# A change to a kernel

A Trainium2 kernel in raw Bass. Each change is traced through the code before it is run; then its result is given, and at the end why.

## The inputs

From the reference program:

~~~python
D_MODEL = 2048
BATCH = 1
SEQ = 256
DEPTH = 1
DA_HEADS = 4
DA_HD = 64
DA_W = DA_HEADS * 2 * DA_HD
SW_HEADS = 8
SW_KV = 2
SW_HD = 64
WINDOW = 128
SW_QW = SW_HEADS * SW_HD
SW_KW = SW_KV * SW_HD
MB_HEADS = 8
MB_HD = 64
MB_W = MB_HEADS * MB_HD
MB_BLOCK = 256
MB_TOPK = 3
MB_CHUNK = 32
Q_BLOCK = 128
N_BUCKETS = 32
MAX_DIST = 128
N_ATT_HEADS = DA_HEADS + SW_HEADS + MB_HEADS
N_BRANCH = 3
IN_W = 3 * DA_W + SW_QW + 2 * SW_KW + 3 * MB_W + N_BRANCH * D_MODEL
D_FF = 5632
CONV_W = 3
EPS = 1e-6
DEPTH_2 = 2
SB_HEADS = 8
SB_HEAD_DIM = 128
SB_WIDTH = SB_HEADS * SB_HEAD_DIM
POOL_WINDOWS = (2, 4, 8, 16)
POOL_GROUPS = len(POOL_WINDOWS)
POOL_WIDTH = D_MODEL - SB_WIDTH
POOL_GROUP_DIM = POOL_WIDTH // POOL_GROUPS
MIX_WIDTH = SB_WIDTH + POOL_WIDTH
EVEN_IN = 4 * SB_WIDTH + 2 * POOL_WIDTH
BLOCK_Q = 128
RWKV_HEAD_DIM = 64
RWKV_HEADS = D_MODEL // RWKV_HEAD_DIM
DECAY_LORA = 96
ICLR_LORA = 96
GN_EPS = 64e-5
L2_EPS = 1e-12
LN_EPS = 1e-5
N_EVEN = (DEPTH_2 + 1) // 2
def setup_inputs(seed=0):
    out = dict(first_inputs(seed))
    for name, value in second_inputs(seed + 1).items():
        if name != "x":
            out[name + "_2"] = value
    return out
def setup_inputs(seed=0):
    import zlib
    import numpy as np
    out = dict(_drawn_inputs(seed))
    spreads = {}
    factors = {'diff_subln_g': 3.129,
     'sinks': 5.254,
     'post_mix_g': 2.949,
     'pre_ffn_g': 3.091,
     'post_ffn_g': 4.315,
     'conv_b': 2.994,
     'od_w1_2': 8.0,
     'od_w2_2': 8.0,
     'od_a0_2': 7.562,
     'od_k_k_2': 23.03,
     'od_k_a_2': 4.981,
     'od_gn_w_2': 6.75,
     'od_gn_b_2': 25.304}
    for name, (base, spread) in spreads.items():
        noise = np.random.default_rng([zlib.crc32(name.encode()), seed]).standard_normal(out[name].shape)
        drawn = base * np.exp(spread * noise) if base else spread * noise
        out[name] = __import__('jax').numpy.asarray(drawn.astype(out[name].dtype))
    for name, factor in factors.items():
        out[name] = (out[name] * factor).astype(out[name].dtype)
    return out
~~~

## The kernel

This version passes the check below. Parts that the changes do not touch are left out, as marked.

~~~python
import math
from contextlib import ExitStack
import numpy as np
import concourse.bass as bass
from concourse import mybir
F32 = mybir.dt.float32
F32R = mybir.dt.float32r
ALU = mybir.AluOpType
ACT = mybir.ActivationFunctionType
AX = mybir.AxisListType
D = 2048
KT = D // 128
S = 256
D_FF = 5632
FT_TILES = D_FF // 128
PANEL = 512
# ... lines 17 to 26 left out
def bucket_rows():
# ... lines 28 to 35 left out
    rows = np.zeros((128, 384), np.float32)
    rows[bucket, i] = 1.0
    rows[:32, dist < 0] = 0.0
    rows[32] = dist < 0
    rows[33] = dist >= 128
    return rows
def constant_tables():
# ... lines 43 to 48 left out
    t = {"ident": eye, "flip": flip, "buckets": bucket_rows(), "marks": marks}
# ... lines 50 to 82 left out
class Job:
    def __init__(self, name, weights, panels, chunks, stationary, looped):
        self.name, self.panels, self.chunks = name, panels, chunks
# ... lines 86 to 88 left out
        self.g0 = self.p0 = 0
    def place(self, g0, p0):
        self.g0, self.p0 = g0, p0
        return g0 + self.panels * self.chunks, p0 + self.panels
def build(nc, a, segments="ABCD"):
# ... lines 94 to 101 left out
    def sem(name):
        if name not in semaphores:
            semaphores[name] = ctx.enter_context(nc.semaphore(name))
        return semaphores[name]
# ... lines 106 to 110 left out
    raw = [at(f"raw{i}", [128, 4, PANEL], F32, 8 * i) for i in range(4)]
    wh = [at(f"w_high{i}", [128, 2, PANEL], F32R, 32 + 4 * i) for i in range(4)]
    wl = [at(f"w_low{i}", [128, 2, PANEL], F32R, 48 + 4 * i) for i in range(4)]
    AHEAD = 3
    X = at("X", [128, 2, D], F32, 64)
    ident = at("ident", [128, 128], F32, 80)
# ... lines 117 to 123 left out
    PS = [ctx.enter_context(nc.psum_tensor(f"bank{i}", [128, 512], F32)) for i in range(8)]
    jobs = []
    plan = {}
    def add_job(name, weights, panels, chunks, stationary, looped):
        j = Job(name, weights, panels, chunks, stationary, looped)
        g, p = (jobs[-1].g0 + jobs[-1].panels * jobs[-1].chunks,
                jobs[-1].p0 + jobs[-1].panels) if jobs else (0, 0)
        j.place(g, p)
        jobs.append(j)
        plan[name] = j
    def kview(w):
        return w.rearrange("(k p) n -> p k n", p=128)
    def chunk_of(g):
        for j in jobs:
            if g < j.g0 + j.panels * j.chunks:
                return j, (g - j.g0) // j.chunks, (g - j.g0) % j.chunks
        return None, 0, 0
    def width_of(g):
        j, p, _ = chunk_of(g)
        return 0 if j is None else j.weights(p)[3]
    def load_weights(sp):
        for j in jobs:
            def one(p, g, c, wait=True, slot=0):
# ... lines 147 to 149 left out
                sp.dma_start(raw[slot][:, :, 0:width],
                             w[:, k0 + 4 * c:k0 + 4 * c + 4, bass.ds(col, width)]
                             ).then_inc(sem(f"raw_loaded{slot}"), 16)
            if not j.looped:
                for p in range(j.panels):
                    for c in range(j.chunks):
# ... lines 156 to 158 left out
                        g = j.g0 + p * j.chunks + c
                        one(p, g, c, g >= 4, g % 4)
            else:
                first = 0
                if j.g0 == 0:
                    for p in range(j.looped):
                        for c in range(j.chunks):
                            g = p * j.chunks + c
                            one((0, p), g, c, g >= 4, g % 4)
                    first = 1
                with sp.Fori(first, j.panels // j.looped) as i:
                    for q in range(j.looped):
                        for c in range(j.chunks):
                            n = q * j.chunks + c
                            one(i * j.looped + q if j.looped == 1 else (i, q),
                                i * (j.looped * j.chunks) + (j.g0 + n), c, True, n % 4)
    def split_high(act, u, n, width, first_uses):
# ... lines 176 to 178 left out
        if not (isinstance(u, int) and u < 4):
            act.wait_ge(sem("w_used"), u - 3)
        act.activation(wh[n % 4][:, :, 0:width], raw_half, ACT.Copy).then_inc(sem("w_high_made"), 1)
# ... lines 182 to 186 left out
    def split_units(eng, high, j, first, count, i=None):
        for m in range(first + AHEAD, first + AHEAD + count):
            n = 2 * j.g0 + m
            if i is None:
                w = width_of(n // 2)
                if not w or n == 2 * plan["odd_out"].g0 + AHEAD:
# ... lines 193 to 197 left out
            else:
                per = j.looped * j.chunks
                last = j.g0 + (j.panels // j.looped - 1) * per + m // 2
                if not width_of(last):
                    raise ValueError("a looped job cannot end the stream")
                if high:
                    split_high(eng, i * (2 * per) + n, n, PANEL, i * (4 * per) + 16 * (n // 8 + 1))
                else:
                    split_low(eng, i * (2 * per) + n, n, PANEL)
    def splits(eng, high, j, g_rel, count, i=None):
        split_units(eng, high, j, 2 * g_rel, 2 * count, i)
    def split_early(eng, high):
        n = 2 * plan["odd_out"].g0 + AHEAD
        if high:
            split_high(eng, n, n, PANEL, 16 * (n // 8 + 1))
        else:
            split_low(eng, n, n, PANEL)
    def splits_begin(eng, high):
        for n in range(AHEAD):
            if high:
# ... lines 218 to 224 stand in the diff
        pe.wait_ge(sem("acc_free"), P + 1)
        for c in range(j.chunks):
            hi, lo, k0 = j.stationary(p_static, c)
            for half in range(2):
                n = (2 * (j.g0 + (p_static if isinstance(p_static, int) else p_static[1]) * j.chunks + c) + half) % 4
                pe.wait_ge(sem("w_low_made"), g * 2 + (2 * c + half + 1))
                for k in (2 * half, 2 * half + 1):
                    if ready is not None:
                        ready(c, k)
                    for t in range(2):
                        xh = hi[:, k0 + k, 128 * t:128 * t + 128]
                        xl = lo[:, k0 + k, 128 * t:128 * t + 128]
                        b = acc[t][:, 0:width]
                        pe.matmul(b, xh, wh[n][:, k % 2, 0:width], start=(c == 0 and k == 0), stop=False)
                        pe.matmul(b, xh, wl[n][:, k % 2, 0:width], start=False, stop=False)
# ... lines 240 to 245 stand in the diff
        if free is not None:
            free()
# ... lines 248 to 258 stand in the diff
        if ready_first is not None:
            ready_first(None, None)
        with pe.Fori(0, j.panels // j.looped) as i:
# ... lines 262 to 268 stand in the diff
                    splits(act, True, j, c, 1)
# ... lines 270 to 276 stand in the diff
        per = j.looped * j.chunks
        with act.Fori(0, j.panels // j.looped) as i:
            for q in range(j.looped):
                splits(act, True, j, q * j.chunks, j.chunks, i)
                evacuate(act, j, (i, q), i * per + (j.g0 + (q + 1) * j.chunks),
                         lambda t: out((i, q), t), None if free is None else lambda: free((i, q)))
                if post:
                    post((i, q))
    def run_vec(vec, j, post=None, each=None):
        if not j.looped:
            for p in range(j.panels):
                for c in range(p * j.chunks, (p + 1) * j.chunks):
                    splits(vec, False, j, c, 1)
                    if each:
                        each(c)
                if post:
                    post(p)
            return
        with vec.Fori(0, j.panels // j.looped) as i:
            for q in range(j.looped):
                splits(vec, False, j, q * j.chunks, j.chunks, i)
                if post:
                    post((i, q))
    def panel_number(j, p):
        return j.p0 + p if isinstance(p, int) else p[0] * j.looped + (j.p0 + p[1])
    def panel_index(j, p):
        return p if isinstance(p, int) else p[0] * j.looped + p[1]
    class Turn:
        count = high = 0
        def __init__(self, tiles, split):
            self.tiles, self.split = tiles, split
            self.first, self.first_high = Turn.count, Turn.high
# ... lines 309 to 311 left out
    def turn_pe(pe, turn, src, ready):
        for n in range(turn.tiles // 2):
            m = turn.first + n
            ready(n)
            if m >= 4:
                pe.wait_ge(sem("turned_read"), m - 3)
            for k in range(2):
                for t in range(2):
                    tr = pe.transpose(PS[4 + m % 4][:, 256 * k + 128 * t:256 * k + 128 * t + 128],
                                      src(2 * n + k, t), ident[:, :])
            tr.then_inc(sem("turned"), 1)
    def turn_high(act, turn, out, scale=None):
        for n in range(turn.tiles // 2):
            m = turn.first + n
            act.wait_ge(sem("turned"), m + 1)
            bank = PS[4 + m % 4]
            if scale is None or scale(2 * n) is None:
                act.activation(out[:, 2 * n:2 * n + 2, :], bank[:, :], ACT.Copy
                               ).then_inc(sem("x_high_made"), 1)
            else:
                act.activation(out[:, 2 * n, :], bank[:, 0:256], ACT.Copy, scale=scale(2 * n))
                act.activation(out[:, 2 * n + 1, :], bank[:, 256:512], ACT.Copy,
                               scale=scale(2 * n + 1)).then_inc(sem("x_high_made"), 1)
    def turn_low(vec, turn, hi, lo, scale=None):
        for n in range(turn.tiles // 2):
            m = turn.first + n
            vec.wait_ge(sem("x_high_made"), turn.first_high + n + 1)
            bank = PS[4 + m % 4]
            if scale is None or scale(2 * n) is None:
                vec.tensor_tensor(lo[:, 2 * n:2 * n + 2, :],
                                  bank[:, :].rearrange("p (k s) -> p k s", k=2),
                                  hi[:, 2 * n:2 * n + 2, :].bitcast(F32), ALU.subtract
                                  ).then_inc(sem("turned_read"), 1)
            else:
# ... lines 346 to 350 left out
                op.then_inc(sem("turned_read"), 1)
    def turned_ready(pe, turn):
        def ready(c, k):
            if c is None:
                pe.wait_ge(sem("turned_read"), turn.first + turn.tiles // 2)
            elif k % 2 == 0:
                pe.wait_ge(sem("turned_read"), turn.first + 2 * c + k // 2 + 1)
        return ready
    class Root:
        count = 0
        def __init__(self, col, width, n, eps):
            self.at = slice(col, col + width)
            self.n, self.eps = n, eps
            self.first = Root.count
# ... lines 365 to 369 left out
    def root_act(act, r):
        act.wait_ge(sem("mean_made"), r.first + 1)
        act.activation(stat[:, r.at], stat[:, r.at], ACT.Sqrt).then_inc(sem("root_made"), 1)
    def root_vec_2(vec, r):
        vec.wait_ge(sem("root_made"), r.first + 1)
        vec.reciprocal(stat[:, r.at], stat[:, r.at]).then_inc(sem("inverse_made"), 1)
        vec.wait_ge(sem("inverse_made"), r.first + 1)
    def square_sums(act, src, cols, junk, ready):
        ready()
# ... lines 379 to 389 left out
    def start_act(act):
        act.dma_start(X[:, :, :], XR).then_inc(sem("x_loaded"), 16)
        act.dma_start(ident[:, :], table("ident")).then_inc(sem("start_loaded"), 16)
        for n, (name, rows) in enumerate((("pre_mix_g", 16), ("pre_ffn_g", 16))):
# ... lines 394 to 402 left out
    def start_pe(pe):
        pe.wait_ge(sem("start_loaded"), 16 * 8)
        pe.transpose(PS[4][:, 0:128], vec_in[:, :], ident[:, :])
        for i in range(4):
            tr = pe.transpose(PS[5][:, 88 * i:88 * i + 88], conv_in[:, i, :], ident[0:88, 0:88])
        tr.then_inc(sem("gains_turned"), 1)
        pe.wait_ge(sem("gains_ready"), 1)
    def start_vec(vec):
        vec.memset(small[:, :], 0.0).then_inc(sem("acc_free"), 2)
# ... lines 412 to 421 left out
    PR = [at(f"a_probs{i}", [128, 384], F32, PH + 92 + 1.5 * i) for i in range(2)]
# ... lines 423 to 436 left out
    BR = [at(f"a_branch{i}", [128, 2, PANEL], F32, PH + 104 + 4 * i) for i in range(2)]
    BG = [at(f"a_gate_bias{i}", [128, PANEL], F32, PH + 112 + 2 * i) for i in range(2)]
# ... lines 439 to 446 left out
    if "A" in segments:
        w_in_v = kview(a["w_in"][0])
        add_job("qkv", lambda p: (w_in_v, 0, PANEL * p, PANEL if p < 7 else 256), 8, 4,
                lambda p, c: (xh, xl, 4 * c), 0)
        add_job("gates", lambda p: (w_in_v, 0, ((p if isinstance(p, int) else p[0] * 2 + p[1]) * PANEL) + GATES, PANEL),
                12, 4, lambda p, c: (xh, xl, 4 * c), 2)
        w_branch = [kview(a[n][0]) for n in ("w_oa", "w_ob", "w_oc")]
        add_job("branches", lambda p: (w_branch[p % 3], 0, PANEL * (p // 3), PANEL), 12, 1,
                lambda p, c: (yh, yl, 4 * (p % 3)), 0)
        w_out_v = kview(a["w_out"][0])
        add_job("mix_out", lambda p: (w_out_v, 0, PANEL * p, PANEL), 4, 4,
# ... lines 458 to 472 left out
    def a_pool(gp):
# ... lines 474 to 484 left out
        for h in range(20):
            if h >= 4:
                gp.wait_ge(sem("scores"), last_use[h - 4] + 1)
            for q, (c, w) in enumerate(((0, 128), (128, 256))):
                src = bass.AP(tensor=bias_rows.tensor, offset=384 * h + 128 * (1 - q), ap=[[1, 128], [1, w]])
# ... lines 490 to 492 left out
        for p in range(12):
            if p >= 2:
                gp.wait_ge(sem("gate_biased"), p - 1)
            gp.dma_start(BG[p % 2][:, :], a["b_gate"][0, PANEL * p:PANEL * p + PANEL].partition_broadcast(128)
# ... lines 497 to 504 left out
    def a_pe(pe):
        turn_pe(pe, TA_h, lambda k, t: XN[:, t, 128 * k:128 * k + 128], lambda n: pe.wait_ge(sem("x_normed"), 1))
# ... lines 507 to 509 left out
        run_pe(pe, plan["qkv"], turned_ready(pe, TA_h))
        jq = plan["qkv"]
        def ft_ready(n):
            pe.wait_ge(sem("acc_free"), jq.p0 + jq.panels + 2)
            if n == 6:
                pe.wait_ge(sem("k_swapped"), 1)
        turn_pe(pe, TA_f, ft_source, ft_ready)
        for i in range(len(U) + 2):
            if i < len(U):
# ... lines 519 to 521 left out
                if i == 0:
                    pe.wait_ge(sem("turned_read"), TA_f.first + 11)
# ... lines 524 to 531 left out
            if 1 <= i <= len(U):
# ... lines 533 to 536 left out
                for b in range(3):
                    tr = pe.transpose(PS[6 + n % 2][:, 128 * b:128 * b + 128], PR[n % 2][:, 128 * b:128 * b + 128],
                                      ident[:, :])
                tr.then_inc(sem("probs_transposed"), 1)
# ... lines 541 to 554 left out
        turn_pe(pe, TA_y, lambda k, t: PJ[:, t, (128 * k if k < 8 else 512 + 128 * k):(128 * k if k < 8 else 512 + 128 * k) + 128],
                y_ready)
        run_pe(pe, plan["gates"])
        run_pe(pe, plan["branches"], lambda c, k: pe.wait_ge(sem("turned_read"), TA_y.first + 6) if k == 0 else None)
        turn_pe(pe, TA_m, lambda k, t: MX[:, t, 128 * k:128 * k + 128],
                lambda n: pe.wait_ge(sem("mix_made"), 3 * (n // 2 + 1)))
        run_pe(pe, plan["mix_out"], turned_ready(pe, TA_m))
    def a_act(act):
# ... lines 563 to 568 left out
        run_act(act, plan["qkv"], lambda p, t: PJ[:, t, PANEL * p:PANEL * p + (PANEL if p < 7 else 256)])
        for i in range(len(U) + 1):
# ... lines 571 to 584 left out
            if i >= 1:
# ... lines 586 to 589 left out
                act.activation(PT[n % 2][:, :], PS[6 + n % 2][:, 0:384], ACT.Copy).then_inc(sem("probs_turned"), 1)
# ... lines 591 to 599 left out
        run_act(act, plan["gates"], lambda p, t: GA[:, t, bass.ds((p[0] * 2 + p[1]) * PANEL, PANEL)])
        jb = plan["branches"]
        def gate(p):
            n, b = p // 3, p % 3
            col = b * D + n * PANEL
            act.wait_ge(sem("gate_biased"), 12)
            act.activation(GA[:, :, col:col + PANEL], GA[:, :, col:col + PANEL], ACT.Sigmoid)
            if p >= 2:
                act.wait_ge(sem("mix_made"), p - 1)
        run_act(act, jb, lambda p, t: BR[p % 2][:, t, :], free=gate)
        turn_high(act, TA_m, mh)
        run_act(act, plan["mix_out"], lambda p, t: YA[:, t, PANEL * p:PANEL * p + PANEL])
        square_sums(act, lambda t: YA[:, t, :], 10, JK,
                    lambda: act.wait_ge(sem("acc_free"), plan["mix_out"].p0 + 4 + 2))
# ... lines 614 to 619 left out
    def a_vec(vec):
# ... lines 621 to 636 left out
        vec.scalar_tensor_tensor(out=small[:, 37:38], in0=small[:, 35:36], scalar=-0.2, in1=small[:, 34:35],
                                 op0=ALU.add, op1=ALU.subtract).then_inc(sem("a_vec"), 1)
        vec.wait_ge(sem("a_vec"), 2)
        run_vec(vec, plan["qkv"])
        jq = plan["qkv"]
        vec.wait_ge(sem("acc_free"), jq.p0 + jq.panels + 2)
        vec.tensor_copy(KS[:, :, 0:64], PJ[:, :, 2112:2176])
        vec.tensor_copy(KS[:, :, 64:128], PJ[:, :, 2048:2112]).then_inc(sem("k_swapped"), 1)
        for n in range(11):
            vec.wait_ge(sem("turned"), TA_f.first + n + 1)
            q = n in (0, 1, 4, 5, 7, 8)
            m = TA_f.first + n
            vec.tensor_scalar(FT[:, 2 * n:2 * n + 2, :], PS[4 + m % 4][:, :].rearrange("p (k s) -> p k s", k=2),
                              0.125 if q else 1.0, None, ALU.mult).then_inc(sem("turned_read"), 1)
# ... lines 651 to 700 left out
        def bias(p):
            P = panel_number(jg, p)
            vec.wait_ge(sem("acc_free"), P + 3)
            i, q = p
            vec.wait_ge(sem(f"gate_bias_loaded{q}"), i * 16 + 16)
            g = GA[:, :, bass.ds((i * 2 + q) * PANEL, PANEL)]
            vec.tensor_tensor(g, g, BG[q][:, :].unsqueeze(1).to_broadcast([128, 2, PANEL]), ALU.add
                              ).then_inc(sem("gate_biased"), 1)
        run_vec(vec, jg, bias)
        jb = plan["branches"]
        def mix(p):
            n, b = p // 3, p % 3
            vec.wait_ge(sem("acc_free"), jb.p0 + p + 3)
            g = GA[:, :, b * D + n * PANEL:b * D + n * PANEL + PANEL]
            m = MX[:, :, n * PANEL:n * PANEL + PANEL]
# ... lines 716 to 722 left out
        run_vec(vec, jb, mix)
        turn_low(vec, TA_m, mh, ml)
        run_vec(vec, plan["mix_out"])
# ... lines 726 to 746 left out
    UP = [at(f"b_up{q}", [128, 2, PANEL], F32, 64 + 4 * q) for q in range(2)]
# ... lines 748 to 753 left out
    if "B" in segments:
        w_up_v, w_down_v = kview(a["w_up"][0]), kview(a["w_down"][0])
        add_job("up", lambda p: (w_up_v, 0, p[0] * PANEL + D_FF * p[1] if not isinstance(p, int) else 0, PANEL),
                22, 4, lambda p, c: (bh, bl, 4 * c), 2)
        add_job("down", lambda p: (w_down_v, 0, PANEL * p, PANEL), 4, 11, lambda p, c: (fh, fl, 4 * c), 0)
# ... lines 759 to 768 left out
    def b_pe(pe):
        turn_pe(pe, TB_h, lambda k, t: BN[:, t, 128 * k:128 * k + 128], lambda n: pe.wait_ge(sem("b_normed"), 1))
        j = plan["up"]
        turned_ready(pe, TB_h)(None, None)
        def turn_up(i, q, first=False):
            pe.wait_ge(sem("acc_free"), i * 2 + (j.p0 + q + 3))
            for b in range(2):
                if not first:
                    pe.wait_ge(sem("convolved"), i * 4 + (2 * q + b - 3))
                bank = PS[4 + 2 * q + b]
                for k in range(2):
                    for t in range(2):
                        f = 2 * b + k
                        tr = pe.transpose(bank[:, 256 * k + 128 * t:256 * k + 128 * t + 128],
                                          UP[q][:, t, 128 * f:128 * f + 128], ident[:, :])
                tr.then_inc(sem("up_turned"), 1)
        def products(i, q):
            panel_products(pe, j, (i, q), i * 8 + (j.g0 + q * 4), i * 2 + (j.p0 + q))
# ... lines 787 to 799 left out
        run_pe(pe, plan["down"], lambda c, k: pe.wait_ge(sem("ff_low_made"), c + 1) if k == 0 else None)
    def b_act(act):
# ... lines 802 to 807 left out
        def panel(i, q, free):
            splits(act, True, j, q * 4, 4, i) if not isinstance(i, int) else splits(act, True, j, i * 8 + q * 4, 4)
            if free:
                act.wait_ge(sem("up_turned"), i * 4 + (2 * q - 2))
            evacuate(act, j, (i, q), i * 8 + (j.g0 + 4 * q + 4), lambda t: UP[q][:, t, :])
# ... lines 813 to 824 left out
        def high(i):
            act.wait_ge(sem("ff_made"), i + 1)
            act.activation(fh[:, bass.ds(i * 4, 4), :], CV[1][:, :, :], ACT.Copy).then_inc(sem("ff_high_made"), 1)
        def gate_tap(i, free):
            if free:
                act.wait_ge(sem("ff_made"), i)
            last_tap(i, 0)
        def value_tap(i, free):
            if free:
# ... lines 834 to 855 left out
        run_act(act, jd, lambda p, t: YB[:, t, PANEL * p:PANEL * p + PANEL])
        square_sums(act, lambda t: YB[:, t, :], 14, JB2, lambda: act.wait_ge(sem("acc_free"), jd.p0 + 4 + 2))
        root_act(act, RT_f)
    JB2 = at("b_squares_out", [128, 1, D], F32, PH + 24)
    def b_vec(vec):
# ... lines 861 to 868 left out
        def panel(i, q, first=0, count=4):
            at = q * 4 + first
            splits(vec, False, j, at, count, i) if not isinstance(i, int) else splits(vec, False, j, i * 8 + at, count)
        def taps(i, q, free):
            if free:
                vec.wait_ge(sem("last_tap"), i * 4 + (2 * q - 2))
            src = conv[:, :, bass.ds(i * 4 + 44 * q, 4)]
            vec.tensor_copy(CW[:, q, :, :], src).then_inc(sem("taps_ready"), 1)
            vec.wait_ge(sem("taps_ready"), i * 2 + (q + 1))
        def older_taps(i, q, between=None):
            for b in range(2):
                if b and between:
                    between()
# ... lines 882 to 897 left out
        def low(i):
            vec.wait_ge(sem("ff_high_made"), i + 1)
            vec.tensor_tensor(fl[:, bass.ds(i * 4, 4), :], CV[1][:, :, :], fh[:, bass.ds(i * 4, 4), :].bitcast(F32),
                              ALU.subtract).then_inc(sem("ff_low_made"), 1)
        def gate(i, free, between=None):
            taps(i, 0, free)
            older_taps(i, 0, between)
        def value(i, free, between=None):
            taps(i, 1, free)
            older_taps(i, 1, between)
# ... lines 908 to 927 left out
        run_vec(vec, plan["down"])
# ... lines 929 to 935 left out
    ch = at("c_x_high", [128, KT, S], F32R, PH)
    cl = at("c_x_low", [128, KT, S], F32R, PH + 16)
    PC = at("c_proj", [128, 2, 6144], F32, PH + 32)
# ... lines 939 to 945 left out
    m_ones = at("c_minus_ones", [128, 128], F32, PH + 115.5)
    before = at("c_before", [128, 128], F32, PH + 116)
    hidden = at("c_hidden", [128, 128], F32, PH + 116.5)
    PL = at("c_pooled", [128, 8, S], F32, PH + 80)
    WP = at("c_pool_weights", [128, 2, 4, 256], F32, PH + 88)
    YC = at("c_out", [128, 2, D], F32, PH + 80)
# ... lines 952 to 959 stand in the diff
    def diagonal(x):
        return x[:, :].rearrange("p (b s) -> p b s", b=3)[:, 0:3:2, :]
    def c_ready(e):
        if "B" in segments:
            e.wait_ge(sem("ffn_added"), 4)
        else:
            e.wait_ge(sem("x_loaded"), 16)
    def c_pool(gp):
        c_ready(gp)
        for g in range(4):
            gp.dma_start(pools[:, g, 0:256], table(f"pool{g}a")).then_inc(sem("c_loaded"), 16)
            gp.dma_start(pools[:, g, 256:384], table(f"pool{g}b")).then_inc(sem("c_loaded"), 16)
        gp.dma_start(prow[:, :], a["ev_pool_scale_2"][0].partition_broadcast(128)).then_inc(sem("c_loaded"), 16)
        gp.dma_start(suffix[:, :], table("suffix")).then_inc(sem("c_loaded"), 16)
        gp.dma_start(m_ones[:, :], table("minus_ones")).then_inc(sem("c_loaded"), 16)
        gp.dma_start(before[:, :], table("before")).then_inc(sem("c_loaded"), 16)
        gp.dma_start(hidden[:, :], table("hidden")).then_inc(sem("c_loaded"), 16)
        gp.wait_ge(sem("stick_values"), 8)
        for g in range(4):
            gp.dma_start(WP[:, :, g, :], a["ev_w_pool_2"][0, g].rearrange("(k p) n -> p k n", p=128)
                         ).then_inc(sem("pool_weights_loaded"), 16)
# ... lines 981 to 995 stand in the diff
                if i >= 2:
                    pe.wait_ge(sem("stick_exp"), i - 1)
                pe.matmul(bank[:, 0:256], FC[:, 8 + h, 0:128], FC[:, h, :], start=True, stop=True)
                pe.matmul(bank[:, 256:384], FC[:, 8 + h, 128:256], FC[:, h, 128:256], start=False, stop=True,
                          skip_group_check=True).then_inc(sem("stick_scores"), 1)
            if 1 <= i <= 8:
# ... lines 1002 to 1005 left out
                pe.matmul(diagonal(bank[:, 0:384]), ident[:, :], hidden[:, :].unsqueeze(1).to_broadcast([128, 2, 128]),
# ... lines 1007 to 1009 left out
            if i >= 2:
                n = i - 2
                bank, w = PS[6 + n % 2], WT[n % 2]
                pe.wait_ge(sem("stick_exp"), n + 1)
                if n >= 2:
                    pe.wait_ge(sem("mixed_made"), n - 1)
                v = [PC[:, t, 2048 + 128 * n:2048 + 128 * n + 128] for t in range(2)]
                pe.matmul(bank[:, 0:128], w[:, 0:128], v[0], start=True, stop=True)
# ... lines 1018 to 1025 stand in the diff
                          start=(k == 0), stop=True, skip_group_check=True)
# ... lines 1027 to 1054 stand in the diff
                if i >= 2:
                    act.wait_ge(sem("softplus_made"), i - 1)
                act.activation(t[:, :], PS[4 + i % 2][:, 0:384], ACT.Abs).then_inc(sem("softplus_parts"), 1)
                act.wait_ge(sem("softplus_parts"), 3 * i + 1)
                act.activation(t[:, :], t[:, :], ACT.Exp, scale=-1.0).then_inc(sem("softplus_parts"), 1)
                act.wait_ge(sem("softplus_parts"), 3 * i + 2)
                act.activation(t[:, :], t[:, :], ACT.Ln, bias=1.0).then_inc(sem("softplus_parts"), 1)
            if i >= 1:
                n = i - 1
                act.wait_ge(sem("stick_logs"), n + 1)
# ... lines 1065 to 1085 stand in the diff
                if i >= 2:
                    vec.wait_ge(sem("stick_logs"), i - 1)
                vec.scalar_tensor_tensor(out=sp[:, :], in0=PS[4 + i % 2][:, 0:384], scalar=0.0, in1=TC[i % 2][:, :],
                                         op0=ALU.max, op1=ALU.add).then_inc(sem("softplus_made"), 1)
                vec.wait_ge(sem("softplus_made"), i + 1)
                vec.tensor_tensor(diagonal(sp), diagonal(sp), mask, ALU.mult).then_inc(sem("softplus_masked"), 1)
# ... lines 1092 to 1111 stand in the diff
    NORMS = {}
    def norm_act(act, n):
        n = n if "C" in segments else 0
        act.wait_ge(sem("variance_ready"), n + 1)
        act.activation(nstat[:, 94:96], nstat[:, 94:96], ACT.Sqrt).then_inc(sem("deviation_made"), 1)
    def norm_vec(vec, y, rows, loaded, job, done, n):
# ... lines 1118 to 1124 left out
        vec.wait_ge(sem("acc_free"), job.p0 + job.panels + 2)
# ... lines 1126 to 1128 left out
        for t in range(2):
            behind(1) if t == 0 else behind(0)
            for c in range(4):
                op = vec.bn_stats(small[:, 24 * t + 6 * c:24 * t + 6 * c + 6], X[:, t, PANEL * c:PANEL * c + PANEL])
# ... lines 1133 to 1147 left out
        for i, f in enumerate((ALU.mult, ALU.add)):
            for t in range(2):
                behind(1 if i == 0 or t == 0 else 0)
                op = vec.tensor_tensor(X[:, t, :], X[:, t, :], rows[:, i, :], f)
# ... lines 1152 to 1162 left out
    DS = [at(f"d_staged{i}", [128, 2, PANEL], F32, PH + 112 + 4 * i) for i in range(2)]
    LW = [at(f"d_lora_in{i}", [128, KT, LORA], F32, PH + 80 + 6 * i) for i in range(2)]
    TH = at("d_lora", [LORA, 2, S], F32, 84)
    GW = 256
# ... lines 1167 to 1179 left out
    tk, tw, ta, tq, tr, te, tn, tb = [at(f"d_t{i}", [128, 2, GW], F32, PH + 74 + 2 * i) for i in range(8)]
# ... lines 1181 to 1202 left out
    both = d_tables[:, 7 * 64:9 * 64]
# ... lines 1204 to 1215 left out
    if "D" in segments:
        for n, (name, w) in enumerate((("r", "od_w_r_2"), ("k", "od_w_k_2"), ("v", "od_w_v_2"), ("g", "od_w_g_2"))):
            wv = kview(a[w][0])
            add_job("odd_" + name, (lambda wv: lambda p: (wv, 0, PANEL * p, PANEL))(wv), 4, 4,
                    (lambda n: lambda p, c: (dh[n % 2], dl[n % 2], 4 * c))(n), 0)
        w_oo = kview(a["od_w_o_2"][0])
        add_job("odd_out", lambda p: (w_oo, 0, PANEL * p, PANEL), 4, 4, lambda p, c: (oh, ol, 4 * c), 0)
# ... lines 1223 to 1254 left out
    def group_loads(sp):
        for par in range(2):
            sp.wait_ge(sem(f"rkvg_stored{par}"), 16 * 8)
        sp.wait_ge(sem("w_low_made"), 2 * (plan["odd_out"].g0 + 2))
# ... lines 1259 to 1285 left out
    def prep_pe(pe, n, part):
# ... lines 1287 to 1305 left out
        if part in (5, 6):
# ... lines 1307 to 1310 left out
            for j in (0, 1) if part == 5 else (2, 3):
                if j >= 2:
                    await_step(pe, "prep_act", f"turned{j - 2}", n)
                t, p = j // 2, j % 2
                for q, src in enumerate((AQ[par], tr, NEG_B[par], KH[par])):
                    tr_ = pe.transpose(PS[6 + j % 2][:, 128 * q:128 * q + 128], src[:, t, 128 * p:128 * p + 128],
                                       ident[:, :])
                tr_.then_inc(sem("prep_pe"), 1)
    def prep_act(act, n, part):
# ... lines 1320 to 1332 left out
        if part == 3:
            await_step(act, "prep_pe", "sums", n)
            cs = PS[6][:, :].rearrange("p (t n) -> p t n", t=2)
            act.activation(tr[:, :, :], cs, ACT.Exp, scale=-C)
# ... lines 1337 to 1340 left out
        if part in (5, 6):
            if part == 5 and n >= 2:
                await_step(act, "state_vec", "rx2", n - 2)
            for j in (0, 1) if part == 5 else (2, 3):
                await_step(act, "prep_pe", f"turn{j}", n)
                inc(act.activation(FR[par][:, j, :], PS[6 + j % 2][:, :], ACT.Copy))
    def prep_pool(gp, n, part):
# ... lines 1348 to 1355 left out
        if part == 3:
# ... lines 1357 to 1359 left out
            inc(gp.tensor_tensor(tr[:, :, :], r[:, :, :], tr[:, :, :], ALU.mult))
# ... lines 1361 to 1455 left out
    def level_act(act, n, k, stage):
        if stage == "T":
            for t in range(2):
                await_step(act, "level_pe", f"{k}T{t}", n)
                act.activation(XT[n % 2][t][:, :, :], level_bank(t), ACT.Copy).then_inc(sem("level_act"), 1)
# ... lines 1461 to 1580 left out
    def state_act(act, n, step):
        for name, bank, out in (("r0", 2, R0), ("w", 3, WW), ("xq", 2, XQ), ("o0", 3, O0)):
            if step == name:
                await_step(act, "state_pe", name, n)
                act.activation(out[:, :, :], PS[bank][:, :].rearrange("p (t n) -> p t n", t=2), ACT.Copy
                               ).then_inc(sem("state_act"), 1)
    def state_vec(vec, n, step):
# ... lines 1588 to 1616 left out
        if step == "ru":
# ... lines 1618 to 1621 left out
            for q in range(2):
                o = OO[:, :, :].rearrange("p t (k h e) -> p t k h e", k=2, h=2)[:, :, :, q, :]
                first = O0[:, :, :].rearrange("p t (k h e) -> p t k h e", k=2, h=2)[:, :, :, q, :]
                inc(vec.tensor_tensor(o, first, PS[4 + q][:, 0:256].rearrange("p (t k e) -> p t k e", t=2, k=2),
# ... lines 1626 to 1630 left out
    def pipeline(eng, level, state, prep, post, score):
# ... lines 1632 to 1636 left out
        for n in range(GROUPS + 1):
            for half in range(1, 11):
# ... lines 1639 to 1645 left out
                if n >= 1 and half in POST_AT:
                    post(eng, n - 1, POST_AT[half])
# ... lines 1648 to 1705 left out
    def d_pool(gp):
# ... lines 1707 to 1711 left out
        for k, name in enumerate(GEMMS):
            j = plan["odd_" + name]
            for p in range(4):
                gp.wait_ge(sem("acc_free"), j.p0 + p + 3)
                gp.dma_start(kept[k].rearrange("(t p) d -> p t d", p=128)[:, :, PANEL * p:PANEL * p + PANEL],
# ... lines 1717 to 1719 left out
        first = tables["level0"][0]
        gp.dma_start(d_tables[:, :], a["tables"][:, first:first + D_TABLES]).then_inc(sem("d_loaded"), 16)
# ... lines 1722 to 1725 left out
        for rows, n in ((STEPS_I, 40), (FIRST_I, 8)):
            gp.tensor_copy(rows[:, :, :, :].rearrange("p a h s -> p (a h) s"),
                           ident_b.unsqueeze(1).to_broadcast([128, n, 64])).then_inc(sem("identities_made"), 1)
        pipeline(gp, idle, idle, prep_pool, post_pool, idle)
        gp.wait_ge(sem("turned"), TD_o.first + 8)
# ... lines 1731 to 1734 left out
    def d_pe(pe):
        turn_pe(pe, TD_x, lambda k, t: X[:, t, 128 * k:128 * k + 128], lambda n: d_ready(pe))
# ... lines 1737 to 1742 left out
        for n, name in enumerate(GEMMS):
            run_pe(pe, plan["odd_" + name], (lambda n: lambda c, k: pe.wait_ge(sem("mix_low_made"), 4 * n + c + 1)
# ... lines 1745 to 1749 left out
        turn_pe(pe, TD_o, lambda k, t: OT[:, t, 128 * k:128 * k + 128],
                lambda n: await_step(pe, "post_pool", "out", n))
        run_pe(pe, plan["odd_out"], turned_ready(pe, TD_o))
    def d_act(act):
        def high(n, i):
            k = slice(4 * i, 4 * i + 4)
            act.wait_ge(sem("mixed"), 4 * (0, 3, 4, 5)[n] + i + 1)
            act.activation(dh[n % 2][:, k, :], MT[:, k, :], ACT.Copy).then_inc(sem("mix_high_made"), 1)
        for n in range(8):
            m = TD_x.first + n
            act.wait_ge(sem("turned"), m + 1)
            act.activation(xT[:, 2 * n:2 * n + 2, :], PS[4 + m % 4][:, :].rearrange("p (k s) -> p k s", k=2), ACT.Copy
                           ).then_inc(sem("turned_read"), 1)
# ... lines 1763 to 1766 left out
        def free(p):
            if stores[0] >= 2:
                act.wait_ge(sem(f"rkvg_stored{p % 2}"), 16 * (stores[0] // 2))
            stores[0] += 1
        def lora(i):
            act.wait_ge(sem("lora_products"), i + 1)
            act.activation(TH[:, i, :], PS[4 + i][0:LORA, 0:S], ACT.Tanh if i == 0 else ACT.Copy
                           ).then_inc(sem("lora_hidden"), 1)
        for n, name in enumerate(GEMMS):
            def post(p, n=n):
                if n == 0 and p in (1, 2):
                    lora(p - 1)
            def each(c, n=n):
                first = 12 if n == 0 else 5
# ... lines 1781 to 1787 stand in the diff
        run_act(act, plan["odd_out"], lambda p, t: YD[:, t, PANEL * p:PANEL * p + PANEL])
        norm_act(act, 1)
    def d_vec(vec):
        def shift(i):
            k = slice(4 * i, 4 * i + 4)
            vec.wait_ge(sem("turned_read"), TD_x.first + 2 * i + 2)
# ... lines 1794 to 1817 left out
        for n, name in enumerate(GEMMS):
            def each(c, n=n):
                if n == 0:
                    if c < 12:
                        mixed("wak"[c // 4], c % 4)
                    else:
                        low(1, c - 12)
                elif n < 3 and c < 4:
                    mixed(GEMMS[n + 1], c)
                elif n < 3 and 5 <= c < 9:
                    low(n + 1, c - 5)
            run_vec(vec, plan["odd_" + name], None, each)
# ... lines 1830 to 1832 left out
        run_vec(vec, plan["odd_out"])
# ... lines 1834 to 1872 left out
def kernel(**inputs):
# ... lines 1874 to 1883 left out
    args["tables"] = nc.dram_tensor("in_tables", tables.shape, F32, kind="ExternalInput").ap()
# ... lines 1885 to 1888 left out
~~~

## The check

Each version is built for the chip and then run in the instruction-level simulator with its race detector on. The run must end, and the outputs must be finite and agree with the reference within bounds. A version can fail by a data race, a semaphore race, a deadlock, NaN or inf, wrong values, a read of memory that it has not written, or a refusal by the build. The simulator fills memory that was never written with NaN and refuses most reads of bytes that still belong to an earlier tile.

## Change 1, to the kernel above

~~~diff
--- before.py
+++ after.py
@@ -218,7 +218,7 @@
                 split_high(eng, n, n, width_of(n // 2), 16)
             else:
                 split_low(eng, n, n, width_of(n // 2))
-    def panel_products(pe, j, p_static, g, P, ready=None):
+    def panel_products(pe, j, p_static, g, P, ready=None, each=None):
         width = j.weights(p_static)[3]
         par = (j.p0 + (p_static if isinstance(p_static, int) else p_static[1])) % 2
         acc = [PS[2 * par + t] for t in range(2)]
@@ -240,6 +240,8 @@
                         mm = pe.matmul(b, xl, wh[n][:, k % 2, 0:width], start=False,
                                        stop=(c == j.chunks - 1 and k == 3))
                 mm.then_inc(sem("w_used"), 1)
+            if each is not None:
+                each(c)
     def evacuate(act, j, p_static, g_end, out, free=None, f=ACT.Copy):
         width = j.weights(p_static)[3]
         par = (j.p0 + (p_static if isinstance(p_static, int) else p_static[1])) % 2
@@ -248,11 +250,12 @@
         act.wait_ge(sem("w_used"), g_end * 2)
         act.activation(out(0), PS[2 * par][:, 0:width], f)
         act.activation(out(1), PS[2 * par + 1][:, 0:width], f).then_inc(sem("acc_free"), 1)
-    def run_pe(pe, j, ready_first=None, between=None):
+    def run_pe(pe, j, ready_first=None, between=None, each=None):
         if not j.looped:
             for p in range(j.panels):
                 r = ready_first if p == 0 else None
-                panel_products(pe, j, p, j.g0 + p * j.chunks, j.p0 + p, r)
+                panel_products(pe, j, p, j.g0 + p * j.chunks, j.p0 + p, r,
+                               None if each is None else (lambda p: lambda c: each(p * j.chunks + c))(p))
                 if between:
                     between(p)
             return
@@ -262,7 +265,7 @@
             for q in range(j.looped):
                 panel_products(pe, j, (i, q), i * (j.looped * j.chunks) + (j.g0 + q * j.chunks),
                                i * j.looped + (j.p0 + q))
-    def run_act(act, j, out, free=None, post=None, each=None, f=ACT.Copy):
+    def run_act(act, j, out, free=None, post=None, each=None, f=lambda p: ACT.Copy):
         if not j.looped:
             for p in range(j.panels):
                 for c in range(p * j.chunks, (p + 1) * j.chunks):
@@ -270,7 +273,7 @@
                     if each:
                         each(c)
                 evacuate(act, j, p, j.g0 + (p + 1) * j.chunks, lambda t: out(p, t),
-                         None if free is None else lambda: free(p), f)
+                         None if free is None else lambda: free(p), f(p))
                 if post:
                     post(p)
             return
@@ -952,8 +955,9 @@
     LN = at("c_norm_rows", [128, 2, D], F32, PH + 96)
     if "C" in segments:
         w_ev = kview(a["ev_w_in_2"][0])
-        add_job("even_in", lambda p: (w_ev, 0, (p if isinstance(p, int) else p[0] * 2 + p[1]) * PANEL, PANEL),
-                12, 4, lambda p, c: (ch, cl, 4 * c), 2)
+        add_job("even_qkv", lambda p: (w_ev, 0, (p if isinstance(p, int) else p[0] * 2 + p[1]) * PANEL, PANEL),
+                6, 4, lambda p, c: (ch, cl, 4 * c), 2)
+        add_job("even_rest", lambda p: (w_ev, 0, (6 + p) * PANEL, PANEL), 6, 4, lambda p, c: (ch, cl, 4 * c), 0)
         w_eo = kview(a["ev_w_out_2"][0])
         add_job("even_out", lambda p: (w_eo, 0, PANEL * p, PANEL), 4, 4, lambda p, c: (ch, cl, 4 * c), 0)
         TC_x, TC_f, TC_m = Turn(16, True), Turn(16, False), Turn(16, True)
@@ -981,15 +985,24 @@
         gp.wait_ge(sem("mixed_made"), 12)
         for i, n in enumerate(("ln_g_2", "ln_b_2")):
             gp.dma_start(LN[:, i, :], a[n][0].partition_broadcast(128)).then_inc(sem("c_norm_loaded"), 16)
+    STICK_AT, POOL_AT = 4, 16
     def c_pe(pe):
         turn_pe(pe, TC_x, lambda k, t: X[:, t, 128 * k:128 * k + 128], lambda n: c_ready(pe))
-        run_pe(pe, plan["even_in"], turned_ready(pe, TC_x))
-        j = plan["even_in"]
-        turn_pe(pe, TC_f, lambda k, t: PC[:, t, 128 * k:128 * k + 128],
-                lambda n: pe.wait_ge(sem("acc_free"), j.p0 + j.panels + 2))
-        pe.wait_ge(sem("turned_read"), TC_f.first + 8)
-        pe.wait_ge(sem("c_loaded"), 16 * 13)
-        for i in range(8 + 2):
+        run_pe(pe, plan["even_qkv"], turned_ready(pe, TC_x))
+        def rows(n):
+            if n == 0:
+                pe.wait_ge(sem("acc_free"), plan["even_qkv"].p0 + 6 + 2)
+            m = TC_f.first + n
+            pe.wait_ge(sem("turned_read"), m - 3)
+            for k in (2 * n, 2 * n + 1):
+                for t in range(2):
+                    tr = pe.transpose(PS[4 + m % 4][:, 256 * (k % 2) + 128 * t:256 * (k % 2) + 128 * t + 128],
+                                      PC[:, t, 128 * k:128 * k + 128], ident[:, :])
+            tr.then_inc(sem("turned"), 1)
+        def stick(i):
+            if i == 0:
+                pe.wait_ge(sem("turned_read"), TC_f.first + 8)
+                pe.wait_ge(sem("c_loaded"), 16 * 13)
             if i < 8:
                 h = i
                 bank = PS[4 + i % 2]
@@ -1018,8 +1031,11 @@
                 pe.matmul(bank[:, 128:256], w[:, 128:256], v[0], start=True, stop=False)
                 pe.matmul(bank[:, 128:256], w[:, 256:384], v[1], start=False, stop=True
                           ).then_inc(sem("stick_values"), 1)
-        for g in range(4):
-            bank = PS[g]
+        def pool_sums(g):
+            bank = PS[4 + g]
+            if g == 0:
+                pe.wait_ge(sem("acc_free"), plan["even_rest"].p0 + 4 + 2)
+                pe.wait_ge(sem("mixed_made"), 8)
             for k in range(2):
                 c = 4096 + 256 * g + 128 * k
                 pe.matmul(bank[:, 256 * k:256 * k + 256], PC[:, 0, c:c + 128], pools[:, g, 0:256],
@@ -1027,28 +1043,34 @@
                 mm = pe.matmul(bank[:, 256 * k + 128:256 * k + 256], PC[:, 1, c:c + 128], pools[:, g, 256:384],
                                start=False, stop=True, skip_group_check=True)
             mm.then_inc(sem("pool_sums"), 1)
-        pe.wait_ge(sem("pool_weights_loaded"), 64)
-        for g in range(4):
+        def pool_products(g):
             bank = PS[4 + g]
+            if g == 0:
+                pe.wait_ge(sem("pool_weights_loaded"), 64)
             pe.wait_ge(sem("pooled"), g + 1)
-            if g == 0:
-                pe.wait_ge(sem("mixed_made"), 8)
-                pe.wait_ge(sem("stick_exp"), 8)
             for t in range(2):
                 for k in range(2):
                     mm = pe.matmul(bank[:, 256 * t:256 * t + 256], PL[:, 2 * g + k, 128 * t:128 * t + 128],
                                    WP[:, k, g, :], start=(k == 0), stop=(k == 1))
             mm.then_inc(sem("pool_products"), 1)
-        turn_pe(pe, TC_m, lambda k, t: PC[:, t, 128 * k:128 * k + 128], lambda n: pe.wait_ge(sem("mixed_made"), 12))
+        def each(c):
+            if c < STICK_AT:
+                rows(2 * c)
+                rows(2 * c + 1)
+            if STICK_AT <= c < STICK_AT + 10:
+                stick(c - STICK_AT)
+            if POOL_AT <= c < POOL_AT + 4:
+                pool_sums(c - POOL_AT)
+            if POOL_AT + 2 <= c < POOL_AT + 6:
+                pool_products(c - POOL_AT - 2)
+        run_pe(pe, plan["even_rest"], each=each)
+        turn_pe(pe, TC_m, lambda k, t: PC[:, t, 128 * k:128 * k + 128],
+                lambda n: pe.wait_ge(sem("mixed_made"), 8 if n < 4 else 5 + n))
         run_pe(pe, plan["even_out"], turned_ready(pe, TC_m))
     def c_act(act):
         turn_high(act, TC_x, ch)
-        j = plan["even_in"]
-        run_act(act, j, lambda p, t: PC[:, t, bass.ds((p[0] * 2 + p[1]) * PANEL, PANEL)])
-        act.wait_ge(sem("acc_free"), j.p0 + j.panels + 2)
-        act.activation(PC[:, :, 3072:4096], PC[:, :, 3072:4096], ACT.Silu)
-        act.activation(PC[:, :, 5120:6144], PC[:, :, 5120:6144], ACT.Silu).then_inc(sem("silu_made"), 1)
-        for i in range(8 + 1):
+        run_act(act, plan["even_qkv"], lambda p, t: PC[:, t, bass.ds((p[0] * 2 + p[1]) * PANEL, PANEL)])
+        def stick(i):
             if i < 8:
                 t = TC[i % 2]
                 act.wait_ge(sem("stick_scores"), i + 1)
@@ -1065,21 +1087,27 @@
                 if n >= 2:
                     act.wait_ge(sem("stick_values"), n - 1)
                 act.activation(WT[n % 2][:, :], PS[4 + n % 2][:, 0:384], ACT.Exp).then_inc(sem("stick_exp"), 1)
+        def each(c):
+            if STICK_AT < c <= STICK_AT + 9:
+                stick(c - STICK_AT - 1)
+        run_act(act, plan["even_rest"], lambda p, t: PC[:, t, (6 + p) * PANEL:(7 + p) * PANEL], None, None, each,
+                lambda p: ACT.Copy if p in (2, 3) else ACT.Silu)
         turn_high(act, TC_m, ch)
         run_act(act, plan["even_out"], lambda p, t: YC[:, t, PANEL * p:PANEL * p + PANEL])
         norm_act(act, 0)
     def c_vec(vec):
         turn_low(vec, TC_x, ch, cl)
-        run_vec(vec, plan["even_in"])
-        for n in range(8):
+        run_vec(vec, plan["even_qkv"])
+        freed = plan["even_rest"].p0 + 2
+        def rows(n):
             m = TC_f.first + n
             vec.wait_ge(sem("turned"), m + 1)
             vec.tensor_scalar(FC[:, 2 * n:2 * n + 2, :], PS[4 + m % 4][:, :].rearrange("p (k s) -> p k s", k=2),
                               128 ** -0.5 if n < 4 else 1.0, None, ALU.mult).then_inc(sem("turned_read"), 1)
-        vec.wait_ge(sem("silu_made"), 1)
-        vec.wait_ge(sem("c_loaded"), 16 * 13)
         mask = before[:, :].unsqueeze(1).to_broadcast([128, 2, 128])
-        for i in range(8 + 2):
+        def stick(i):
+            if i == 0:
+                vec.wait_ge(sem("c_loaded"), 16 * 13)
             if i < 8:
                 sp = SP[i % 2]
                 vec.wait_ge(sem("softplus_parts"), 3 * i + 3)
@@ -1092,20 +1120,40 @@
             if i >= 2:
                 n = i - 2
                 vec.wait_ge(sem("stick_values"), n + 1)
+                vec.wait_ge(sem("acc_free"), freed + 1 + n // 4)
                 vec.tensor_tensor(PC[:, :, 128 * n:128 * n + 128], PS[6 + n % 2][:, 0:256].rearrange("p (t e) -> p t e", t=2),
                                   PC[:, :, 3072 + 128 * n:3072 + 128 * n + 128], ALU.mult).then_inc(sem("mixed_made"), 1)
-        for g in range(4):
+        def pooled(g):
             vec.wait_ge(sem("pool_sums"), g + 1)
-            vec.tensor_copy(PL[:, 2 * g:2 * g + 2, :], PS[g][:, :].rearrange("p (k s) -> p k s", k=2)
+            vec.tensor_copy(PL[:, 2 * g:2 * g + 2, :], PS[4 + g][:, :].rearrange("p (k s) -> p k s", k=2)
                             ).then_inc(sem("pooled"), 1)
-        for g in range(4):
+        def pool_out(g):
+            return PC[:, :, 1024 + 256 * g:1024 + 256 * g + 256]
+        def scaled(g):
             vec.wait_ge(sem("pool_products"), g + 1)
-            m = PC[:, :, 1024 + 256 * g:1024 + 256 * g + 256]
-            vec.tensor_tensor(m, PS[4 + g][:, :].rearrange("p (t n) -> p t n", t=2),
+            vec.tensor_tensor(pool_out(g), PS[4 + g][:, :].rearrange("p (t n) -> p t n", t=2),
                               prow[:, 256 * g:256 * g + 256].unsqueeze(1).to_broadcast([128, 2, 256]), ALU.mult
                               ).then_inc(sem("pool_scaled"), 1)
+        def gated(g):
             vec.wait_ge(sem("pool_scaled"), g + 1)
-            vec.tensor_tensor(m, m, PC[:, :, 5120 + 256 * g:5120 + 256 * g + 256], ALU.mult).then_inc(sem("mixed_made"), 1)
+            vec.wait_ge(sem("acc_free"), freed + 5 + g // 2)
+            vec.tensor_tensor(pool_out(g), pool_out(g), PC[:, :, 5120 + 256 * g:5120 + 256 * g + 256], ALU.mult
+                              ).then_inc(sem("mixed_made"), 1)
+        def each(c):
+            if 1 <= c <= 4:
+                rows(2 * c - 2)
+                rows(2 * c - 1)
+            if STICK_AT < c <= STICK_AT + 10:
+                stick(c - STICK_AT - 1)
+            if POOL_AT < c <= POOL_AT + 4:
+                pooled(c - POOL_AT - 1)
+            if POOL_AT + 2 < c <= POOL_AT + 6:
+                scaled(c - POOL_AT - 3)
+            if POOL_AT + 5 < c <= POOL_AT + 7:
+                gated(c - POOL_AT - 6)
+        run_vec(vec, plan["even_rest"], None, each)
+        gated(2)
+        gated(3)
         turn_low(vec, TC_m, ch, cl)
         run_vec(vec, plan["even_out"])
         norm_vec(vec, YC, LN, "c_norm_loaded", plan["even_out"], "even_normed", 0)
@@ -1781,7 +1829,7 @@
                 if n < 3 and first <= c < first + 4:
                     high(n + 1, c - first)
             run_act(act, plan["odd_" + name], lambda p, t: DS[p % 2][:, t, :], free, post, each,
-                    ACT.Silu if name == "g" else ACT.Copy)
+                    lambda p, name=name: ACT.Silu if name == "g" else ACT.Copy)
         split_early(act, True)
         pipeline(act, level_act, state_act, prep_act, post_act, idle)
         turn_high(act, TD_o, oh)
~~~

### Trace

1. Hunks in diff order.
   - `panel_products` and `run_pe` gain `each`, called after each chunk.
   - `run_act` now takes `f` as a function of the panel.
   - `even_in` (12 looped panels) becomes `even_qkv` (6 panels, looped by 2) and `even_rest` (6 panels, unrolled).
   - `c_pe`: the rows of TC_f, the stick steps and the pool steps move between chunks of `even_rest`. `pool_sums` moves from banks 0..3 to `PS[4 + g]`. The TC_m wait changes from `mixed_made` 12 to `8 if n < 4 else 5 + n`.
   - `c_act`: Silu moves into the evacuation and `silu_made` goes.
   - `c_vec`: its work is distributed over c, with new `acc_free` waits.
   - `d_act`: passes a lambda for `f`.

2. Builder plumbing. `evacuate(..., f(p))` receives an activation for every unlooped panel. The looped path passes no f and keeps `ACT.Copy`. The only printed caller that gave f was the odd job, and it now gives a lambda. Panels and chunks total 12 and 48 as before, so later g0 and p0 are unchanged. `even_rest` reads column `(6 + p) * PANEL`, 3072 to 6143, with int p only. Whether an unseen line still names `even_in` cannot be told.

3. Columns and Silu. Panels 0 and 1 cover 3072..4095, 2 and 3 cover 4096..5119, 4 and 5 cover 5120..6143. Copy goes to `p in (2, 3)` and Silu to the rest, the same columns as the two removed activations. The reads that leaned on `silu_made` now wait on `acc_free`. For n=0 the wait is rest.p0+3, panel 0 evacuated; n=4 gives rest.p0+4, panel 1. Gates g=0,1 wait for rest.p0+7 (panel 4), g=2,3 for rest.p0+8 (panel 5). `pool_sums` waits for rest.p0+6, panels 0..3. All counts match their columns.

4. Can the rows deadlock against the splits? At index c, ACT and VectorE make units 2c+3 and 2c+4, the latter needing unit 2c used, which is the first half of PE chunk c.
   - After chunk 0 PE turns rows 0,1; VectorE reads them at c=1, needing only chunk 1 half 0.
   - Rows 4,5 follow chunk 2 and wait for rows 0,1 (`m - 3`), read at c=1. Rows 6,7 follow chunk 3 and need rows 2,3, read at c=2.
   - `stick(0)` follows chunk 4 and waits for all eight, the last read at c=4, which needs only unit 8, chunk 4 half 0.
   No cycle.

5. Stick steps. PE `stick(i)` follows chunk i+4; ACT and VectorE `stick(i-1)` sit at c=i+4, after splits that need chunk i+4 half 0.
   - First: PE `stick(1)` after chunk 5 uses the softplus made at c=5.
   - Middle: `stick(4)` after chunk 8 needs `stick_exp` 3 from ACT c=8. That follows evacuation of panel 1, which needs only chunk 7 complete. `mixed_made` 1 comes from VectorE c=7.
   - Last: `stick(9)` after chunk 13 needs `stick_exp` 8 from ACT `stick(8)` at c=13, and `mixed_made` 6 from c=12.
   Each wait is met by something placed earlier. The exact lines 1002 to 1009 are left out.

6. Does `pool_sums` take banks still in use? Bank 4 or 5 was last read by ACT's exp, and `stick(9)` waited for `stick_exp` 8. Banks 6 and 7 were last read by the gating multiplies, covered by `pe.wait_ge(sem("mixed_made"), 8)`. The panels accumulate in banks 0..3, so a `start` here clears no bits of theirs: the Trainium skill's PSUM page limits the zero region to one bank. `pool_products(g)` reuses bank 4+g after `pooled` g+1, the copy out of that bank. Closed.

7. SBUF reuse. PL is at PH+80 and WP at PH+88. WP loads after `stick_values` 8. PL is written after `pool_sums`, later on PE than every stick matmul, and matmuls complete in order. LN, PH+96 to PH+112, still waits for `mixed_made` 12, after every use of `prow`. The addresses of FC, TC, SP and WT are not printed. ch is rewritten by ACT only after its last evacuation has waited on all `w_used`.

8. Pool timetable on both sides. PE: sums g after chunk 16+g, products g after chunk 18+g. VectorE: `pooled(g)` at c=17+g, `scaled(g)` at c=19+g, so `scaled(3)` at c=22; `gated(0)` at c=22, `gated(1)` at c=23, gates 2 and 3 after the job. No step waits on a later one, so this does not hang.

9. Does TC_m overwrite a bank still being read? The old wait of 12 came after all four scalings had read banks 4..7. Now turns n=0..3 need only `mixed_made` 8, reached at VectorE c=14. Their other wait is `turned_read` ≥ m-3. TC_m.first is TC_f.first+8, so even n=3 asks only for TC_m.first, met already by the eight rows. Four consecutive m cover every residue of `PS[4 + m % 4]`, so one of n=0..3 transposes into bank 7, whatever the start.

10. What does PE see before that transpose? `scaled(3)` reads `PS[4 + g]` = bank 7 on VectorE at c=22. PE's last VectorE wait before TC_m is `w_low_made` for chunk 23, units 46 and 47. Unit 46 is made at c=21; 47 and 48 are made by the splits at c=22, ahead of `each(22)`. `scaled(3)` follows both in `each(22)`, so waiting for 47 says nothing about it. The first later increments are `pool_scaled`, which PE never awaits, `mixed_made` 9, awaited only at n=4, and unit 49 at c=23, needed only by `even_out`. `acc_free` was last awaited at the start of panel 5.

11. Could the other scalings race too? `scaled(2)` is at c=21, before unit 47 on VectorE's FIFO, and unit 47 is awaited. So banks 4..6 are covered and bank 7 alone is open. In usual timing `scaled(3)` starts near chunk 22 and PE still has chunk 23 to do, so values would probably come out right, but no semaphore forces that. The same bank read by VectorE and written by TensorE is the pair that the PSUM page says raises a collision, and must be guarded per bank.

12. Weighing. Columns, counts and the interleave hold, and no hang or unwritten read appears in printed lines. The one fault is the weakened TC_m wait: a transpose into bank 7 and `scaled(3)`'s read of it have no ordering chain on any schedule. A race detector should report it although values may well be right. The remaining chance is that the detector judges by observed overlap. The forecast is a data race on PSUM bank 7.

Verdict before the run: it fails with a data race (chance of passing: 20 in 100).

### Result

The version failed with a data race.

~~~text
PsumBankConflict: PSUM bank conflict (core 0): PE WRITE(bank7) and the earlier DVE READ(bank7) both use PSUM bank 7, partitions 0-31, and nothing orders them: the earlier instruction is DVE instruction #1111 and engine PE is only synchronized with DVE instructions through #1109.
Prior Instruction I-17031 : DVE TensorTensor wait:S[pool_products]>=4 out=[dt.float32@c_proj_121_set+1792:[[12288, 128], [6144, 2], [1, 256]]] in=[dt.float32@bank7_set:[[512, 128], [1, 512]], dt.float32@c_pool_scale_130_set+768:[[1024, 128], [0, 2], [1, 256]]] op=AluOpType.mult  update:S[pool_scaled]++1
Current Instruction I-6654 :  PE Matmult wait:S[turned_read]>=56 out=[dt.float32@bank7_set:[[512, 128], [1, 128]]] in=[dt.float32@ident_62_set:[[128, 128], [1, 128]], dt.float32@c_proj_121_set+512:[[12288, 128], [1, 128]]] start_tensor_calc=True stop_tensor_calc=True is_transpose=True tile_size=(128, 128) tile_position=(0, 0) 
~~~

## Trying a fix

Steps 9 and 10 found it. `pool_products` at least 4 and column 1792 = 1024 + 768 name `scaled(3)`. `turned_read` at least 56 gives m = 59, bank 7, and source column 512 gives n = 2. PE needs `pool_scaled` at 4 before TC_m.

~~~diff
--- before.py
+++ after.py
@@ -1065,4 +1065,5 @@
                 pool_products(c - POOL_AT - 2)
         run_pe(pe, plan["even_rest"], each=each)
+        pe.wait_ge(sem("pool_scaled"), 4)
         turn_pe(pe, TC_m, lambda k, t: PC[:, t, 128 * k:128 * k + 128],
                 lambda n: pe.wait_ge(sem("mixed_made"), 8 if n < 4 else 5 + n))
~~~

The fourth `pool_scaled` increment is attached to the bank 7 read itself, and the earlier scalings precede it on VectorE, so banks 4 to 7 are all free before TC_m. `scaled(3)` needs products that PE issued after chunk 21, and the splits ahead of it on VectorE need the first half of chunk 22; PE issues both before this wait, so the wait cannot deadlock. No count changes. The turns stay ahead of `mixed_made` 9 to 12. The remaining risk is a later fault hidden by this stop, for instance in left-out lines. Chance of passing: 88 in 100.

The patched version passed the check.

The patched version passed, so the simulator finds bank 7 ordered and no later fault; it was not run on a chip. The wait cures the fault and keeps the interleave. It gives up some overlap: n=0 and n=1, whose banks were already ordered, now also wait for `scaled(3)`. "The turns stay ahead of `mixed_made` 9 to 12" is false: n=4 to 7 wait for those counts, and only the first four turns may precede them.

## Why change 1 failed

The deciding rule, that two engines' accesses to one PSUM bank in the same 32-partition quadrant must be ordered, is what the message applies, and the PSUM page of the Trainium skill supports it: overlap raises `PSUM_COLLISION`, and colliding readers mostly get wrong data. Before the change, `mixed_made` 12 protected these lines, since it came after all four scalings. A chip is therefore exposed to harm; whether the two accesses overlap in time is not run.

The trace in hindsight. The forecast was right. Steps 9 and 10 decided it: the weakened `mixed_made` wait, and `scaled(3)` standing behind units 47 and 48 in c=22. The message fixes what step 9 left open, which turn it is: n=2. Step 11's view that values "would probably come out right" stays not run. Step 10's place for units 47 and 48 follows from `split_units`; the body of `split_low` is left out, as are part of the stick lines in step 5 and the addresses of FC, TC, SP and WT in step 7. The patched version shows that, with this wait added, the simulator finds no other failure in the whole change; no hunk was tested alone.

To carry over. When a wait before reused PSUM banks is lowered to start work earlier, list the last read of each bank by another engine and check that some count the writing engine awaits before its write can be reached only once that read is complete, directly or through a chain of other waits.
